# Two-layer encoder mixing three attention kinds with layer norm over two sequences

A Trainium2 kernel in raw Bass, and a series of changes to it. Each change is traced through the code, then its result is given.

Each trip of `Fori(0, DEPTH)` runs one layer over sequence 0 (4 tiles of 128 rows) and then sequence 1 (8 tiles): transposed input, projections, attention phases A, C and B, and the output projection with residual and layer norm. PE fills the eight PSUM banks, ACT makes high parts and activations, DVE makes low parts and normalisation statistics, Pool splits weights and adds the bias `qkC[:, 1, :]`, and SP moves data. `BankUses` numbers every use of a bank in a layer, so `bank_full` counts, and `bank_free` counts for all uses but `S`, `PT` and `fill`, order writers and readers. The counters `ln_stat`, `ln_sqrt`, `ln_coef`, `ln_norm`, `ln_gain` and `ln_out` pass each row tile from DVE to ACT and back twice, then to Pool and to SP's store, except that DVE itself adds the bias of sequence 1's last tile and signals `ln_last`. At the end of a layer SP waits for every count in `ends` and `last`, clears the semaphores, and releases the next layer with `layer_go`.

## The inputs

The reference program's inputs, by name, type and shape:

~~~text
x_prompt: float32 [1, 512, 1024]
x_sample: float32 [1, 1024, 1024]
ln_in_g: float32 [1024]
ln_in_b: float32 [1024]
t5_table: float32 [32, 8]
w_in: float32 [2, 1024, 2912]
w_uq: float32 [2, 192, 384]
q_norm_g: float32 [2, 192]
kv_norm_g: float32 [2, 128]
w_uk: float32 [2, 128, 256]
w_uv: float32 [2, 128, 256]
sink: float32 [2, 8]
rpb: float32 [2, 4, 15, 31]
w_out: float32 [2, 1024, 1024]
ln_g: float32 [2, 1024]
ln_b: float32 [2, 1024]
~~~

## The kernel

This version passes the check below. Parts that the changes do not touch are left out, as marked.

~~~python
from contextlib import ExitStack
import numpy as np
import concourse.bass as bass
from concourse import mybir
F32 = mybir.dt.float32
F32R = mybir.dt.float32r
BF16 = mybir.dt.bfloat16
ALU = mybir.AluOpType
ACT = mybir.ActivationFunctionType
AX = mybir.AxisListType
P = 128
DM = 1024
KC = DM // P
DEPTH = 2
SEQ_LEN = (512, 1024)
NTILES = tuple(n // P for n in SEQ_LEN)
TMAX = max(SEQ_LEN)
NTMAX = TMAX // P
ALPHA = (2 * DEPTH) ** 0.25
LN_EPS, RMS_EPS = 1e-5, 1e-6
BIG = 1e30
HD = 64
A_HEADS, A_KV = 8, 2
WINDOW, N_BUCKETS, MAX_DIST = 128, 32, 128
B_HEADS, NOPE, ROPE, Q_RANK, KV_RANK = 4, 64, 32, 192, 128
BD = NOPE + ROPE
C_HEADS, GRID_W, KH, KW = 4, 64, 8, 16
ROPE_THETA = 10000.0
A_SCALE, B_SCALE = HD ** -0.5, BD ** -0.5
WI_AQ, WI_AK, WI_AV, WI_BG = 0, 512, 640, 1632
WI_CQ, WI_CK, WI_CV, WI_CG = 1888, 2144, 2400, 2656
IN_W = 2912
H_AG, H_BG, H_CG, H_AV, H_BT, H_CV = 0, 512, 768, 1024, 1152, 1504
H_W = 1760
BT_KV, BT_KR = Q_RANK, Q_RANK + KV_RANK
UW = 256
IN_UNITS = ("ck", "aq0", "aq1", "ak", "cq", "t0", "t1", "t2", "t3", "t5", "t4", "t6")
UNITS = IN_UNITS + ("o0", "o1", "o2", "o3")
NU = len(UNITS)
TOKEN_UNITS = {
# ... lines 41 to 48 left out
WIN_COL = (0, 8, 24, 32)
WIN_TYPE = (0, 1, 1, 2)
TOEP_OFF = (0, -8, -16)
TOEP_ROWS, TOEP_COLS = 23, 64
class Numbered:
    def __init__(self, keys):
        self.number = {k: i + 1 for i, k in enumerate(keys)}
        self.total = len(self.number)
    def __getitem__(self, key):
        return self.number[key]
class BankUses:
    def __init__(self):
        self.taken, self.freed = [0] * 8, [0] * 8
        self.at = {}
    def take(self, key, bank):
        self.at[key] = (bank, self.taken[bank], self.freed[bank])
        self.taken[bank] += 1
        if key[0] not in ("S", "PT", "fill"):
            self.freed[bank] += 1
    def __getitem__(self, key):
        return self.at[key]
def a_units(s):
    return [("A", qt, kv, t) for t in range(4) for qt in range(NTILES[s]) for kv in range(A_KV)]
def c_units(s):
    return [("C", 2 * hp + h, 4 * rb + b) for rb in range(NTILES[s] // 4) for hp in range(2) for b in range(4)
            for h in range(2)]
def b_units(s):
    return [("B", qt, h) for qt in range(NTILES[s]) for h in range(B_HEADS)]
def units_of(phase, s):
    return {"A": a_units, "C": c_units, "B": b_units}[phase](s)
def key_tiles(u, s):
    if u[0] == "A":
        return min(u[1] + 2, NTILES[s]) - max(u[1] - 1, 0)
    if u[0] == "C":
        return 2 if s == 0 else 3
    return NTILES[s]
def halves_of(u, s):
    n = key_tiles(u, s)
    return [range(c, min(c + 4, n)) for c in range(0, n, 4)]
def feature_order(s, u):
    return [(c, j) for c in range(SEQ_LEN[s] // 512) for j in range(1 if u == "ak" else 2)]
def latent_order(s):
    NT = NTILES[s]
    return [x for t in range(NT + 2) for x in (("latT", t), ("bq", t - 2)) if 0 <= x[1] < NT]
def out_order(s):
    NT = NTILES[s]
    return [(u, t) for u in range(2) for t in range(NT)] + [(u, t) for t in range(NT) for u in (2, 3)]
# ... lines 96 to 104 left out
LAG_T, LAG_FIN = 2, 5
FILLERS = {"A": 8}
def encoder_kernel(nc, ins, y_out):
    (x_in, ln_in_g, ln_in_b, t5_table, w_in, w_uq, q_norm_g, kv_norm_g, w_uk, w_uv, sink, rpb,
     w_out, ln_g, ln_b, c_ident, c_onehot, c_pen, c_mask, c_cos, c_sin) = ins
    t5row = nc.dram_tensor("t5row", (A_HEADS, 512), F32, kind="Internal").ap()
    rpb_pad = nc.dram_tensor("rpb_pad", (DEPTH, C_HEADS, TOEP_ROWS, TOEP_COLS), F32, kind="Internal").ap()
    rpb_col = nc.dram_tensor("rpb_col", (C_HEADS, 3, 16, TOEP_ROWS, 32), F32, kind="Internal").ap()
    rpb_tile = nc.dram_tensor("rpb_tile", (2, C_HEADS, 3, P, 384), F32, kind="Internal").ap()
    cg_dram = nc.dram_tensor("cg_dram", (TMAX, 256), F32, kind="Internal").ap()
    cv_dram = nc.dram_tensor("cv_dram", (TMAX, 256), F32, kind="Internal").ap()
    ctx = ExitStack()
    def sb(name, shape, dt=F32, stack=None):
        return (stack or ctx).enter_context(nc.sbuf_tensor(name, shape, dt))
    def sem(name):
        return ctx.enter_context(nc.semaphore(name))
    with ctx:
# ... lines 122 to 153 left out
        with ExitStack() as st:
# ... lines 155 to 162 left out
            with ExitStack() as st2:
# ... lines 164 to 173 left out
                qB_lo = sb("qB_lo", [P, B_HEADS, TMAX], F32R, st2)
                qtok = sb("qtok", [P, NTMAX, B_HEADS * BD], F32, st2)
                rope_q = sb("rope_q", [P, 2, 4, B_HEADS * 16], F32, st2)
        with ExitStack() as st:
# ... lines 178 to 181 left out
        kB_lo = [w[:, 1].rearrange("p k n -> p (k n)").rearrange("p (h n) -> p h n", h=2) for w in (w_hi, w_lo)]
        t5_neg = hT[0:A_HEADS, 0, DM:DM + 512]
        pad_neg = hT[0:C_HEADS * TOEP_ROWS, 1, DM:DM + DEPTH * TOEP_COLS].rearrange("p (l c) -> p l c", l=DEPTH)
        psum = ctx.enter_context(nc.psum_tensor("psum", [P, 8, 512], F32))
        bank = [psum[:, b, :] for b in range(8)]
        S_WIDE = [(0, 1), (2, 3)]
        uses = BankUses()
        mm = [0]
        def take_mm(key):
            uses.take(key, mm[0] % 4)
            mm[0] += 1
        for s, NT in enumerate(NTILES):
            for t in range(NT):
                for hf in range(2):
                    uses.take(("xT", s, t, hf), 4 + (2 * t + hf) % 4)
            for u in IN_UNITS:
                if u in TOKEN_UNITS:
# ... lines 199 to 204 left out
            for ph in "ACB":
                if ph == "B":
                    for t in range(NT):
                        uses.take(("latT", s, t), 4 + t % 4)
                    for t in range(NT):
                        take_mm(("bq", s, t))
# ... lines 211 to 215 left out
                    for t in range(NT):
                        uses.take(("bqT", s, t), 6 + t % 2)
                U = units_of(ph, s)
                for kind, i in pe_steps(ph, s):
                    if kind == "fill":
                        uses.take(("fill", s, ph), 7)
                    elif kind == "S" and ph == "B" and s == 1:
                        for c in range(2):
                            uses.take(("S", s, U[i], c), S_WIDE[i % 2][c])
                    elif kind == "S":
                        uses.take(("S", s, U[i], 0), i % 4)
                    elif kind == "T":
                        for hf in range(len(halves_of(U[i], s))):
                            uses.take(("PT", s, U[i], hf), 4 + half_no % 2)
                            half_no += 1
                    elif i % 4 == 3:
                        uses.take(("O", s, ph, i // 4), 6 + o_no % 2)
                        o_no += 1
            for t in range(NT):
                for hf in range(2):
                    uses.take(("oT", s, t, hf), 4 + (2 * t + hf) % 4)
            for u, t in out_order(s):
                take_mm(("out", s, u, t))
        def halves(s, ph):
            return [(u, hf) for u in units_of(ph, s) for hf in range(len(halves_of(u, s)))]
# ... lines 241 to 246 left out
        def copied_by_act(s, u, hf):
            return half_index[s, (u, hf)] % 2 == 0
        all_units = [(s, u) for s in range(2) for ph in "ACB" for u in units_of(ph, s)]
        all_groups = [(s, ph, g) for s in range(2) for ph in "ACB" for g in range(len(units_of(ph, s)) // 4)]
        bank_full = [sem(f"bank{b}_full") for b in range(8)]
        bank_free = [sem(f"bank{b}_free") for b in range(8)]
        xin_loaded = [sem(f"xin{i}_loaded") for i in range(NTMAX)]
        w_loaded = [sem(f"w_half{i}_loaded") for i in range(2)]
        w_hi_done = [sem(f"w_half{i}_high") for i in range(2)]
# ... lines 256 to 272 left out
        lnp_loaded, y_stored = sem("lnp_loaded"), sem("y_stored")
        z_loaded = [sem(f"z{i}_loaded") for i in range(NTMAX)]
        ln_stat, ln_sqrt, ln_coef, ln_norm, ln_out = (sem("ln_" + n) for n in ("stat", "sqrt", "coef", "norm", "out"))
        ln_gain, ln_last, pre_gain, pre_gb = sem("ln_gain"), sem("ln_last"), sem("pre_gain"), sem("pre_gb")
        dve_step, pool_step = sem("dve_step"), sem("pool_step")
        layer_done, layer_go = sem("layer_done"), sem("layer_go")
# ... lines 279 to 296 left out
        biasC_no = Numbered([(s, u) for s in range(2) for u in c_units(s)])
        ln_no = Numbered([(s, t) for s in range(2) for t in range(NTILES[s])])
        qtok_no = lat_no = ln_no
        b_hi_no = Numbered([x for s in range(2) for x in [("latT", s, t) for t in range(NTILES[s])] +
                            [("bk", s, h, c) for h in range(B_HEADS) for c in range(SEQ_LEN[s] // 512)] +
                            [("bqT", s, t) for t in range(NTILES[s])]])
        def last_use(s, u):
            if u[0] == "o":
                return ("out", s, int(u[1]), NTILES[s] - 1)
            if u in TOKEN_UNITS:
                return (u, s, NTILES[s] - 1)
            return (u, s, 0 if u == "ak" else 1, SEQ_LEN[s] // 512 - 1)
        def weight_parts(i, hf):
# ... lines 310 to 316 left out
            return [(src[:, :, :, j, :], hi[:, :, j, :, :], lo[:, :, j, :, :]) for j in range(2)]
        def split_low(eng, s, i, hf):
            eng.wait_ge(w_hi_done[hf], split_no[s, UNITS[i]])
            for src, hi, lo in weight_parts(i, hf):
                last = eng.tensor_tensor(lo, src, hi.bitcast(F32), ALU.subtract)
            last.then_inc(w_split[hf], 1)
        def wait_full(eng, key):
            b, n, _ = uses[key]
            eng.wait_ge(bank_full[b], n + 1)
            return bank[b]
        def wait_read(eng, key):
            b, _, n = uses[key]
            eng.wait_ge(bank_free[b], n + 1)
        def wait_free(eng, key):
            b, _, n = uses[key]
            if n:
                eng.wait_ge(bank_free[b], n)
            return bank[b]
        def full(key):
            return bank_full[uses[key][0]]
        def free(key):
            return bank_free[uses[key][0]]
        def reversed_keys(ap, k0, n):
            return ap[:, 383 - k0:(383 - k0 - n) if k0 + n < 384 else None:-1]
        def b_scores(s, i):
            return psum[:, 2 * (i % 2):2 * (i % 2) + 2, :] if s else psum[:, i % 4:i % 4 + 1, :]
# ... lines 343 to 351 left out
        x_place = [qA[:, t, :] for t in range(4)] + [qkC[:, 2, :], qkC[:, 3, :], kA[:, :], qA[:, 0, :]]
        pre_bufs = [qA[:, t, :] for t in range(NTILES[0])] + [hT[:, t, 0:DM] for t in range(NTILES[1])]
        block = ctx.enter_context(nc.Block())
        def q_tile(t):
            return slice(t * P, (t + 1) * P)
        def win(ap, s, w):
            rb, b = divmod(w, 4)
            return ap.rearrange("p (r c) -> p r c", c=GRID_W)[:, 8 * rb:8 * rb + 8, 16 * b:16 * b + 16]
# ... lines 360 to 394 left out
        def _(pe):
# ... lines 396 to 399 left out
            def products(key, out, pairs):
                for n, (w, x) in enumerate(pairs):
                    last = nc.tensor.matmul(out, w, x, start=(n == 0), stop=(n == len(pairs) - 1))
                last.then_inc(full(key), 1)
# ... lines 404 to 412 left out
            def wait_parts(s, kind, t0):
                for t in (t0 + 2, t0 + 3):
                    for hf in range(2):
                        wait_read(pe, (kind, s, t, hf))
# ... lines 417 to 467 left out
            def keep_warm(s, ph):
                ps = wait_free(pe, ("fill", s, ph))
                for n in range(FILLERS[ph]):
                    last = nc.tensor.matmul(ps[:, 0:P], ident[:, :], ident[:, :], start=True, stop=True)
                last.then_inc(full(("fill", s, ph)), 1)
            def wait_copied(s, half):
                if copied_by_act(s, *half):
                    pe.wait_ge(pt_act, pt_act_no[s, half])
                else:
                    pe.wait_ge(pt_dve, pt_dve_no[s, half])
# ... lines 478 to 488 left out
            def values(s, i, u):
                okey = ("O", s, u[0], i // 4)
                b = uses[okey][0]
                if i % 4 == 0:
                    wait_free(pe, okey)
# ... lines 494 to 512 left out
                if i % 4 == 3:
                    last.then_inc(bank_full[b], 1)
            with pe.Fori(0, DEPTH) as layer:
                for s, NT in enumerate(NTILES):
                    def x_tiles(tiles):
                        for t in tiles:
                            if s:
                                pe.wait_ge(xin_loaded[t], 16)
                            transposes(s, "xT", t)
                    def rest_of_x(n):
                        if s and n in (1, 2):
                            x_tiles((2 * n + 2, 2 * n + 3))
                        if n % 2 == 0:
                            wait_parts(s, "xT", 2 * n)
# ... lines 527 to 534 left out
                    for ph in "ACB":
                        U = units_of(ph, s)
# ... lines 537 to 570 left out
        def _(act):
            def norm_rows(sems, buf, k):
                act.wait_ge(sems[2], k + 1)
                nc.scalar.activation(buf, buf, ACT.Identity, bias=ln_nm[:, k:k + 1], scale=ln_rs[:, k:k + 1]).then_inc(sems[3], 1)
            def norm_sqrt(sems, k):
                act.wait_ge(sems[0], k + 1)
                nc.scalar.activation(ln_sd[:, k:k + 1], ln_mv[:, k, 1:2], ACT.Sqrt, bias=eps[:, 0:1]).then_inc(sems[1], 1)
            def norm_steps(sems, bufs, k):
                for n, buf in enumerate(bufs):
                    norm_sqrt(sems, k + n)
                    if n:
                        norm_rows(sems, bufs[n - 1], k + n - 1)
            act.wait_ge(pre_mem, 2)
            def store_x(n):
                dst = y_out[0][0, n * P:(n + 1) * P, :] if n < 4 else y_out[1][0, (n - 4) * P:(n - 3) * P, :]
                act.wait_ge(pre_ln[4], n + 1)
                act.dma_start(dst, pre_bufs[n]).then_inc(pre_y, 16)
# ... lines 588 to 625 left out
            def pt_copy(s, u):
                for hf, chunks in enumerate(halves_of(u, s)):
                    if copied_by_act(s, u, hf):
                        ps = wait_full(act, ("PT", s, u, hf))
                        n = len(chunks) * P
                        nc.scalar.activation(pt_sb[:, half_index[s, (u, hf)] % 4, 0:n], ps[:, 0:n], ACT.Copy).then_inc(pt_act, 1)
            layer_ln = (ln_stat, ln_sqrt, ln_coef, ln_norm)
            def norm_last_rows(s):
                t, k = NTILES[s] - 1, ln_no[s, NTILES[s] - 1] - 1
                norm_sqrt(layer_ln, k)
                norm_rows(layer_ln, hT[:, t - 1, 0:DM], k - 1)
                norm_rows(layer_ln, hT[:, t, 0:DM], k)
            with act.Fori(0, DEPTH) as layer:
                pieces = [0, 0]
# ... lines 640 to 651 left out
                for s, NT in enumerate(NTILES):
# ... lines 653 to 698 left out
                    for ph in "ACB":
                        U = units_of(ph, s)
# ... lines 701 to 734 left out
                    split_high(s, NU - 1)
                    norm_steps(layer_ln, [hT[:, t, 0:DM] for t in range(NT - 1)], ln_no[s, 0] - 1)
                    if s:
                        norm_last_rows(s)
# ... lines 739 to 741 left out
        def _(dve):
            chain = [0, pre_step]
            def link(ins):
                chain[0] += 1
                ins.then_inc(chain[1], 1)
                dve.wait_ge(chain[1], chain[0])
            def norm_stats(sems, buf, k):
                nc.vector.bn_stats(ln_st[:, k, 0:6], buf[:, 0:512])
                link(nc.vector.bn_stats(ln_st[:, k, 6:12], buf[:, 512:1024]))
                nc.vector.bn_aggr(ln_mv[:, k, :], ln_st[:, k, :]).then_inc(sems[0], 1)
            def norm_coef(sems, k):
                dve.wait_ge(sems[1], k + 1)
                link(nc.vector.reciprocal(ln_rs[:, k:k + 1], ln_sd[:, k:k + 1]))
                nc.vector.tensor_scalar(ln_nm[:, k:k + 1], ln_mv[:, k, 0:1], ln_rs[:, k:k + 1], -1.0,
                                        ALU.mult, ALU.mult).then_inc(sems[2], 1)
            def norm_gain(norm, gain, buf, k):
                dve.wait_ge(norm, k + 1)
                nc.vector.tensor_tensor(buf, buf, qkC[:, 0, :], ALU.mult).then_inc(gain, 1)
            nc.vector.memset(eps[:, 0:1], LN_EPS).then_inc(pre_mem, 1)
            nc.vector.memset(eps[:, 1:2], RMS_EPS).then_inc(pre_mem, 1)
            for n in range(14):
# ... lines 763 to 774 left out
                if n > 1:
                    if n == 2:
                        dve.wait_ge(pre_gb, 16 * 2)
                    norm_gain(pre_ln[3], pre_gain, pre_bufs[n - 2], n - 2)
            chain[:] = [0, dve_step]
            def low_part(kind, s, t):
                for hf in range(2):
                    key = (kind, s, t, hf)
                    dve.wait_ge(x_hi_done, xh_no[kind, s, t, hf])
                    ps = bank[uses[key][0]]
                    if kind == "oT" and hf == 1:
                        parts = [(ps[:, 0:256].rearrange("p (c n) -> p c n", c=2), x_hi[:, 4:6, q_tile(t)], x_lo[:, 4:6, q_tile(t)])]
                        parts += [(ps[:, 256 + 128 * j:384 + 128 * j].rearrange("p (r c) -> p r c", c=16),
                                   win(x_hi[:, 6 + j, :], s, t), win(x_lo[:, 6 + j, :], s, t)) for j in range(2)]
                    else:
                        c = slice(4 * hf, 4 * hf + 4)
                        parts = [(ps.rearrange("p (c n) -> p c n", c=4), x_hi[:, c, q_tile(t)], x_lo[:, c, q_tile(t)])]
                    for whole, hi, lo in parts:
                        last = nc.vector.tensor_tensor(lo, whole, hi.bitcast(F32), ALU.subtract)
                    last.then_inc(free(key), 1)
# ... lines 795 to 819 left out
            def pt_copy(s, u):
                for hf, chunks in enumerate(halves_of(u, s)):
                    if not copied_by_act(s, u, hf):
                        ps = wait_full(dve, ("PT", s, u, hf))
                        n = len(chunks) * P
                        nc.vector.tensor_copy(pt_sb[:, half_index[s, (u, hf)] % 4, 0:n], ps[:, 0:n]).then_inc(pt_dve, 1)
            def group_rinv(s, ph, g):
                u = units_of(ph, s)[4 * g + 3]
                j = unit_index[s, u] - 3
                dve.wait_ge(probs_done, probs_no[s, u])
                nc.vector.reciprocal(rinv[:, j:j + 4], psums[:, j:j + 4]).then_inc(rinv_done, 1)
            def group_out(s, ph, g):
                dve.wait_ge(gate_scaled, group_no[s, ph, g])
                ps = wait_full(dve, ("O", s, ph, g))
                dst = gate_slice(s, ph, g)
                nc.vector.tensor_tensor(dst, ps[:, 0:256].rearrange("p (q k n) -> p q k n", q=2, k=2), dst,
                                        ALU.mult).then_inc(free(("O", s, ph, g)), 1)
            def norm_tail(s):
                k, t = ln_no[s, NTILES[s] - 1] - 1, NTILES[s] - 1
                norm_coef((ln_stat, ln_sqrt, ln_coef), k)
                for back in (2, 1, 0):
                    norm_gain(ln_norm, ln_gain, hT[:, t - back, 0:DM], k - back)
            with dve.Fori(0, DEPTH) as layer:
                for s, NT in enumerate(NTILES):
                    for t in range(NT):
                        low_part("xT", s, t)
                        if s == 0 and t == 2:
                            split_low(dve, s, 0, 1)
                    if s:
                        norm_tail(0)
                        split_low(dve, s, 1, 1)
                    else:
                        split_low(dve, s, 1, 1)
                        dve.wait_ge(sink_loaded, 16)
                        link(nc.vector.tensor_scalar(nsink[:, :], sink_in[:, :], -1.0, None, ALU.mult))
                    for i, u in enumerate(IN_UNITS):
                        if i:
                            split_low(dve, s, i + 1, 1)
                        if u not in TOKEN_UNITS:
                            continue
# ... lines 860 to 897 left out
                    for ph in "ACB":
                        U = units_of(ph, s)
                        if ph == "A":
                            dve.wait_ge(biasA0_loaded, 16)
                        if ph == "B":
                            for t in range(NT):
                                key = ("latT", s, t)
                                dve.wait_ge(b_hi_done, b_hi_no[key])
                                dve.wait_ge(lat_done, lat_no[s, t])
                                src = bank[uses[key][0]][NOPE:BD, 3 * P:4 * P].unsqueeze(1).broadcast_to([ROPE, 2, P])
                                for k, lo in enumerate(kB_lo):
                                    last = nc.vector.tensor_tensor(lo[NOPE:BD, :, q_tile(t)], src,
                                                                   kB_hi[NOPE:BD, 2 * k:2 * k + 2, q_tile(t)].bitcast(F32), ALU.subtract)
                                last.then_inc(free(key), 1)
                            for h in range(B_HEADS):
                                for c in range(SEQ_LEN[s] // 512):
                                    key = ("bk", s, h, c)
                                    dve.wait_ge(b_hi_done, b_hi_no[key])
                                    tok = slice(512 * c, 512 * (c + 1))
                                    nc.vector.tensor_tensor(kB_lo[h // 2][0:NOPE, h % 2, tok], bank[uses[key][0]][0:NOPE, :],
                                                            kB_hi[0:NOPE, h, tok].bitcast(F32), ALU.subtract).then_inc(free(key), 1)
                            for t in range(NT):
# ... lines 920 to 922 left out
                            for t in range(NT):
                                key = ("bqT", s, t)
                                dve.wait_ge(b_hi_done, b_hi_no[key])
                                nc.vector.tensor_tensor(qB_lo[0:BD, :, q_tile(t)],
                                                        bank[uses[key][0]][0:BD, :].rearrange("p (h n) -> p h n", h=4),
                                                        qB_hi[0:BD, :, q_tile(t)].bitcast(F32), ALU.subtract).then_inc(free(key), 1)
                        for i in range(len(U) + LAG_FIN):
# ... lines 930 to 939 left out
                    for n, t in out_order(s):
                        key = ("out", s, n, t)
                        if t == 0 and n in (1, 2):
                            split_low(dve, s, len(IN_UNITS) + n + 1, 1)
                        if (n, t) == (0, 2):
                            split_low(dve, s, NU - 3, 1)
                        if n == 0:
                            dve.wait_ge(z_loaded[t], 16 * (1 + (s if t < NTILES[0] else 0)))
                        ps = wait_full(dve, key)
                        z = hT[:, t, n * UW:(n + 1) * UW]
                        nc.vector.scalar_tensor_tensor(out=z, in0=z, scalar=ALPHA, in1=ps[:, 0:UW], op0=ALU.mult,
                                                       op1=ALU.add).then_inc(free(key), 1)
                        if n == 3:
                            for m in (2, 3):
                                wait_read(dve, ("out", s, m, t))
                            k = ln_no[s, t] - 1
                            norm_stats((ln_stat, ln_sqrt, ln_coef), hT[:, t, 0:DM], k)
                            if t:
                                norm_coef((ln_stat, ln_sqrt, ln_coef), k - 1)
                            if 1 < t < NT - 1:
                                norm_gain(ln_norm, ln_gain, hT[:, t - 2, 0:DM], k - 2)
                    if s:
                        norm_tail(s)
                        dve.wait_ge(ln_gain, ln_no[s, NT - 1])
                        last = hT[:, NT - 1, 0:DM]
                        nc.vector.tensor_tensor(last, last, qkC[:, 1, :], ALU.add).then_inc(ln_last, 1)
                dve.sem_inc(layer_done, 1)
                dve.wait_ge(layer_go, layer + 1)
            totals["dve_step"] = chain[0]
        @block.gpsimd
        def _(pool):
            chain = [0]
            def link(ins):
                chain[0] += 1
                ins.then_inc(pool_step, 1)
                pool.wait_ge(pool_step, chain[0])
            nc.gpsimd.memset(pad_sb[:, :, :], 0.0).then_inc(pre_pool, 1)
            def norm_bias(gain, out_sem, buf, k):
                pool.wait_ge(gain, k + 1)
                nc.gpsimd.tensor_tensor(buf, buf, qkC[:, 1, :], ALU.add).then_inc(out_sem, 1)
            pool.wait_ge(pre_gb, 16 * 2)
            for n in range(12):
                norm_bias(pre_gain, pre_ln[4], pre_bufs[n], n)
            for n in (9, 10, 11):
                pool.wait_ge(pre_ln[4], n + 1)
                pool.dma_start(y_out[1][0, (n - 4) * P:(n - 3) * P, :], pre_bufs[n]).then_inc(pre_y_last, 16)
            with pool.Fori(0, DEPTH) as layer:
                def rotate(x, c, sn, tmp, done):
                    x1, x2 = x
                    a, b, d, e = tmp
                    nc.gpsimd.tensor_tensor(a, x1, c, ALU.mult)
                    nc.gpsimd.tensor_tensor(b, x2, sn, ALU.mult)
                    nc.gpsimd.tensor_tensor(d, x2, c, ALU.mult)
                    link(nc.gpsimd.tensor_tensor(e, x1, sn, ALU.mult))
                    nc.gpsimd.tensor_tensor(x1, a, b, ALU.subtract)
                    nc.gpsimd.tensor_tensor(x2, d, e, ALU.add).then_inc(done, 1)
                def scale_gates(s, ph, g):
                    j = unit_index[s, units_of(ph, s)[4 * g]]
                    pool.wait_ge(rinv_done, group_no[s, ph, g])
                    dst = gate_slice(s, ph, g)
                    nc.gpsimd.tensor_tensor(dst, dst, rinv[:, j:j + 4].rearrange("p (q k) -> p q k", q=2).unsqueeze(3).broadcast_to([P, 2, 2, 64]),
                                            ALU.mult).then_inc(gate_scaled, 1)
                def bias_rows(s, tiles):
                    for t in tiles:
                        norm_bias(ln_gain, ln_out, hT[:, t, 0:DM], ln_no[s, t] - 1)
                for s, NT in enumerate(NTILES):
                    for i in range(len(IN_UNITS)):
                        split_low(pool, s, i, 0)
                        if s and i == 0:
                            split_low(pool, s, 0, 1)
                            bias_rows(0, range(NTILES[0] - 3, NTILES[0]))
                    pool.wait_ge(bt_scaled, s + 1)
                    rotate((hT[:, 0:NT, H_BT + BT_KR:H_BT + BT_KR + 16], hT[:, 0:NT, H_BT + BT_KR + 16:H_BT + BT_KR + 32]),
                           cos[:, 0:NT, :], sin[:, 0:NT, :], [rope_k[:, k, 0:NT, :] for k in range(4)], rope_k_done)
                    split_low(pool, s, len(IN_UNITS), 0)
                    for g in range(len(a_units(s)) // 4):
                        scale_gates(s, "A", g)
                    pool.wait_ge(mask_loaded, 16 * (s + 1))
                    pool.wait_ge(cg_loaded, 16 * 8 * sum(NTILES[:s + 1]) // 4)
                    U = c_units(s)
                    for i in range(len(U) + 3):
                        if i < len(U):
                            _, h, w = U[i]
                            rb, b = divmod(w, 4)
                            n = key_tiles(U[i], s) * P
                            slot = h // 2
                            if i % 8 == 0:
                                pool.wait_ge(toep_loaded[slot], 16 * (rb + 1 + s))
                            if i >= 3:
                                pool.wait_ge(score_done, score_no[s, U[i - 3]])
                            nc.gpsimd.tensor_tensor(biasC[:, i % 3, 0:n], maskC[:, 4 * s + w, 0:n].bitcast(BF16),
                                                    reversed_keys(toep[:, slot, 3 * (h % 2) + WIN_TYPE[b], :], 0, n), ALU.add).then_inc(biasC_done, 1)
                        if i >= 6 and (i - 6) % 4 == 0:
                            scale_gates(s, "C", (i - 6) // 4)
                    for t in range(NT):
                        wait_read(pool, ("bq", s, t))
                        q = qtok[:, t, :].rearrange("p (h n) -> p h n", h=4)
                        c, sn = (a[:, t, :].unsqueeze(1).broadcast_to([P, 4, 16]) for a in (cos, sin))
                        tmp = [rope_q[:, t % 2, k, :].rearrange("p (h n) -> p h n", h=4) for k in range(4)]
                        rotate((q[:, :, NOPE:NOPE + 16], q[:, :, NOPE + 16:BD]), c, sn, tmp, rope_q_done)
                    for g in range(len(b_units(s)) // 4):
                        scale_gates(s, "B", g)
                    for i in range(len(IN_UNITS) + 1, NU):
                        split_low(pool, s, i, 0)
                    pool.wait_ge(lnp_loaded, 32 * (s + 1))
                    bias_rows(s, range(NT - 1 if s else NT - 3))
                pool.sem_inc(layer_done, 1)
                pool.wait_ge(layer_go, layer + 1)
            totals["pool_step"] = chain[0]
        @block.sync
        def _(sp):
            def spread(src, n):
                return bass.AP(src.tensor, src.offset, [[0, P], [1, n]])
            for n in range(12):
                if n == NTILES[0]:
                    sp.dma_start(qkC[:, 0, :], spread(ln_in_g, DM)).then_inc(pre_gb, 16)
                    sp.dma_start(qkC[:, 1, :], spread(ln_in_b, DM)).then_inc(pre_gb, 16)
                src = x_in[0][0, n * P:(n + 1) * P, :] if n < 4 else x_in[1][0, (n - 4) * P:(n - 3) * P, :]
                sp.dma_start(pre_bufs[n], src).then_inc(pre_x[n], 16)
            for dst, src in ((ident, c_ident), (onehot, c_onehot), (pen, c_pen), (t5_sb, t5_table), (cos, c_cos), (sin, c_sin)):
                sp.dma_start(_all(dst), src).then_inc(pre_const, 16)
# ... lines 1061 to 1065 left out
            with sp.Fori(0, DEPTH) as layer:
                wi = w_in[layer].rearrange("(k p) n -> p k n", p=P)
                wo = w_out[layer].rearrange("(k p) n -> p k n", p=P)
                def load_unit(s, i, hf):
                    u = UNITS[i]
                    if (s, i) != (0, 0):
                        sp.wait_ge(w_split[hf], split_no[s, u] - 1)
                    k = slice(4 * hf, 4 * hf + 4)
                    if u[:2] == "aq":
                        for kv in range(A_KV):
                            c = WI_AQ + P * int(u[2]) + 256 * kv
                            sp.dma_start(w_stage[:, hf, :, P * kv:P * kv + P], wi[:, k, c:c + P]).then_inc(w_loaded[hf], 16)
                        return
                    if u[0] == "o":
                        src = wo[:, k, UW * int(u[1]):UW * int(u[1]) + UW]
                    elif u == "ak":
                        src = wi[:, k, WI_AK:WI_AK + P]
                    else:
                        c = {"cq": WI_CQ, "ck": WI_CK}.get(u) or TOKEN_UNITS[u][0]
                        src = wi[:, k, c:c + UW]
                    sp.dma_start(w_stage[:, hf, :, 0:src.shape[-1]], src).then_inc(w_loaded[hf], 16)
                def load_x(s, t):
                    sp.dma_start(x_place[t], y_out[s][0, q_tile(t), :]).then_inc(xin_loaded[t], 16)
                def store_y(s, tiles):
                    for t in tiles:
                        sp.wait_ge(*((ln_last, 1) if (s, t) == (1, NTILES[1] - 1) else (ln_out, ln_no[s, t])))
                        sp.dma_start(y_out[s][0, q_tile(t), :], hT[:, t, 0:DM]).then_inc(y_stored, 16)
                sp.dma_start(sink_in[:, :], sink[layer].unsqueeze(0).broadcast_to([P, A_HEADS])).then_inc(sink_loaded, 16)
                def spread_columns(h):
                    for ty in range(3):
                        src = rpb_pad[layer][h].rearrange("r c -> (r c)")
                        src = bass.AP(src.tensor, src.offset + 1 - TOEP_OFF[ty], [[1, 16], [TOEP_COLS, TOEP_ROWS], [1, 32]])
                        sp.dma_start(rpb_col[h, ty], src).then_inc(rpb_spread, 16)
                def spread_rows(h):
                    for rt in range(2):
                        for ty in range(3):
                            base = (h * 3 + ty) * 16 * TOEP_ROWS * 32
                            src = bass.AP(rpb_col.tensor, base + (0, 4)[rt] * 32, [[32, 8], [TOEP_ROWS * 32, 16], [1, 384]])
                            sp.dma_start(rpb_tile[rt, h, ty].rearrange("(r c) n -> r c n", c=16), src).then_inc(rpb_spread, 16)
                for s, NT in enumerate(NTILES):
                    T = SEQ_LEN[s]
                    if s == 0:
                        load_unit(s, 0, 0)
                        load_unit(s, 0, 1)
                    else:
                        wait_full(sp, ("xT", s, 0, 1))
                        load_x(s, NT - 1)
                    for i in range(1, len(IN_UNITS)):
                        load_unit(s, i, 0)
                        load_unit(s, i, 1)
                        if s and i == 1:
                            store_y(0, range(NTILES[0] - 3, NTILES[0]))
                        if s == 0 and 1 <= i <= 4:
                            if i == 1:
                                sp.wait_ge(pre_scr, 16 * DEPTH)
                            spread_columns(i - 1)
                        if s == 0 and i == 4:
                            sp.wait_ge(pre_t5, 16)
                            sp.dma_start(biasA0[:, :, :], bass.AP(t5row.tensor, 0, [[1, P], [512 * 4, 2], [1, 384]])
                                         ).then_inc(biasA0_loaded, 16)
                        if s == 0 and 5 <= i <= 8:
                            if i == 5:
                                sp.wait_ge(rpb_spread, 16 * 3 * C_HEADS)
                            spread_rows(i - 5)
                    for b in range(4):
                        wait_read(sp, ("t5", s, NT - 1 - b))
                    sp.dma_start(cv_dram[0:T, :].rearrange("(t p) n -> p t n", p=P), hT[:, 0:NT, H_CV:H_CV + 256]).then_inc(cv_stored, 16)
# ... lines 1133 to 1144 left out
                    def load_toep(k):
                        h = 2 * (k % 2)
                        sp.dma_start(toep[:, k % 2, :, :], rpb_tile[k // 2, h:h + 2].rearrange("h y p n -> p (h y) n")
                                     ).then_inc(toep_loaded[k % 2], 16)
# ... lines 1149 to 1157 left out
                    G = T // 256
# ... lines 1159 to 1177 left out
                    else:
                        sp.wait_ge(y_stored, 16 * NTILES[0])
                    for t in range(NTMAX - 1 if s == 0 else NTILES[0]):
                        load_x(1 - s, t)
                    sp.dma_start(qkC[:, 0, :], ln_g[layer].unsqueeze(0).broadcast_to([P, DM])).then_inc(lnp_loaded, 16)
                    sp.dma_start(qkC[:, 1, :], ln_b[layer].unsqueeze(0).broadcast_to([P, DM])).then_inc(lnp_loaded, 16)
                    for t in range(NT):
                        wait_full(sp, ("oT", s, t, 1))
                        sp.dma_start(hT[:, t, 0:DM], y_out[s][0, q_tile(t), :]).then_inc(z_loaded[t], 16)
                    for i in (NU - 2, NU - 1):
                        load_unit(s, i, 0)
                        load_unit(s, i, 1)
                    if s == 0:
                        load_unit(1, 0, 0)
                        load_unit(1, 0, 1)
                    store_y(s, range(NT - 3))
                ends = [(xin_loaded[t], 16 * (2 if t < NTILES[0] else 1)) for t in range(NTMAX)]
                ends += [(w_loaded[hf], 16 * sum(weight_pieces(u) for u in UNITS) * 2) for hf in range(2)]
                ends += [*((x, split_no.total) for x in w_hi_done + w_split), (lat_done, lat_no.total), (b_hi_done, b_hi_no.total), (x_hi_done, xh_no.total), (silu_done, gate_no.total),
                         (bt_ms, 2), (bt_sqrt, 2), (bt_scaled, 2), (rope_k_done, 2), (rope_q_done, qtok_no.total), (sink_loaded, 16),
                         *((x, 32) for x in biasA_loaded), (biasA0_loaded, 16), (mask_loaded, 32), (toep_loaded[0], 48), (toep_loaded[1], 48), (cv_stored, 32),
                         (cg_stored, 32), (cg_loaded, 16 * 24),
                         (vwin_loaded, 16 * 32), (bw_loaded, 16 * 14), (biasC_done, biasC_no.total), (score_done, score_no.total),
                         (probs_done, probs_no.total), (pt_act, pt_act_no.total), (pt_dve, pt_dve_no.total),
                         (rpb_spread, 16 * 9 * C_HEADS), (rinv_done, group_no.total), (gate_scaled, group_no.total), (lnp_loaded, 64)]
                ends += [(z_loaded[t], 16 * (2 if t < NTILES[0] else 1)) for t in range(NTMAX)]
                ends += [(bank_full[b], uses.taken[b]) for b in range(8)] + [(bank_free[b], uses.freed[b]) for b in range(8)]
                for x, n in ends + [(ln_sqrt, ln_no.total)]:
                    sp.wait_ge(x, n)
                for x, _ in ends:
                    sp.sem_clear(x)
                store_y(1, range(NTILES[1] - 3, NTILES[1]))
                last = [(x, ln_no.total) for x in (ln_stat, ln_sqrt, ln_coef, ln_norm, ln_gain)]
                last += [(ln_out, ln_no.total - 1), (ln_last, 1), (pool_step, totals["pool_step"]), (dve_step, totals["dve_step"]),
                         (layer_done, 4)]
                for x, n in last:
                    sp.wait_ge(x, n)
                for x, _ in last:
                    sp.sem_clear(x)
                sp.wait_ge(y_stored, 16 * 12)
                sp.sem_clear(y_stored)
                sp.sem_inc(layer_go, 1)
def weight_pieces(u):
    return 2 if u[:2] == "aq" else 1
def _all(t):
    return t[:, :, :] if len(t.shape) == 3 else t[:, :]
def t5_buckets():
    rel = np.arange(-WINDOW, WINDOW + 1)
    nb = N_BUCKETS // 2
    exact = nb // 2
    n = np.abs(rel)
    nf = np.maximum(n, 1).astype(np.float32)
    large = exact + (np.log(nf / np.float32(exact)) / np.float32(np.log(MAX_DIST / exact)) * np.float32(nb - exact)).astype(np.int32)
    return np.where(rel > 0, nb, 0) + np.where(n < exact, n, np.minimum(large, nb - 1))
def constants():
# ... lines 1233 to 1251 left out
    ang = np.arange(TMAX, dtype=np.float32)[:, None] * freq[None, :]
    tab = [f(ang.astype(np.float64)).astype(np.float32).reshape(NTMAX, P, half).transpose(1, 0, 2).copy() for f in (np.cos, np.sin)]
    return {"c_ident": ident, "c_onehot": onehot, "c_pen": pen, "c_mask": bits, "c_cos": tab[0], "c_sin": tab[1]}
_INS = ["ln_in_g", "ln_in_b", "t5_table", "w_in", "w_uq", "q_norm_g", "kv_norm_g", "w_uk", "w_uv", "sink", "rpb",
        "w_out", "ln_g", "ln_b"]
def kernel(**inputs):
# ... lines 1258 to 1262 left out
    def dram_in(name, a):
        a = np.ascontiguousarray(a)
        arrays[name] = a
        return nc.dram_tensor(name, a.shape, mybir.dt.from_np(a.dtype), kind="ExternalInput").ap()
# ... lines 1267 to 1269 left out
    y_out = [nc.dram_tensor(f"y{s}", (1, n, DM), F32, kind="ExternalOutput").ap() for s, n in enumerate(SEQ_LEN)]
# ... lines 1271 to 1274 left out
~~~

## The check

Each version is built for the chip and then run in the instruction-level simulator with its race detector on. The run must end, and the outputs must be finite and agree with the reference within bounds. A version can fail by a data race (a PSUM bank conflict among them), a semaphore race, a deadlock, NaN or inf, wrong values, a read of memory that it has not written, or a refusal by the build. The simulator fills memory that was never written with NaN and refuses most reads of bytes that still belong to an earlier tile.

## Change 1, to the kernel above

This one passes the check and is taken as given; a later change starts from it.

~~~diff
--- before.py
+++ after.py
@@ -837,10 +837,12 @@
             def norm_tail(s):
                 k, t = ln_no[s, NTILES[s] - 1] - 1, NTILES[s] - 1
                 norm_coef((ln_stat, ln_sqrt, ln_coef), k)
-                for back in (2, 1, 0):
-                    norm_gain(ln_norm, ln_gain, hT[:, t - back, 0:DM], k - back)
+                norm_gain(ln_norm, ln_gain, hT[:, t - 1, 0:DM], k - 1)
+                norm_gain(ln_norm, ln_gain, hT[:, t, 0:DM], k)
             with dve.Fori(0, DEPTH) as layer:
                 for s, NT in enumerate(NTILES):
+                    if s:
+                        split_low(dve, s, 0, 1)
                     for t in range(NT):
                         low_part("xT", s, t)
                         if s == 0 and t == 2:
@@ -956,7 +958,7 @@
                             norm_stats((ln_stat, ln_sqrt, ln_coef), hT[:, t, 0:DM], k)
                             if t:
                                 norm_coef((ln_stat, ln_sqrt, ln_coef), k - 1)
-                            if 1 < t < NT - 1:
+                            if t > 1:
                                 norm_gain(ln_norm, ln_gain, hT[:, t - 2, 0:DM], k - 2)
                     if s:
                         norm_tail(s)
@@ -1006,8 +1008,7 @@
                     for i in range(len(IN_UNITS)):
                         split_low(pool, s, i, 0)
                         if s and i == 0:
-                            split_low(pool, s, 0, 1)
-                            bias_rows(0, range(NTILES[0] - 3, NTILES[0]))
+                            bias_rows(0, (NTILES[0] - 2, NTILES[0] - 1))
                     pool.wait_ge(bt_scaled, s + 1)
                     rotate((hT[:, 0:NT, H_BT + BT_KR:H_BT + BT_KR + 16], hT[:, 0:NT, H_BT + BT_KR + 16:H_BT + BT_KR + 32]),
                            cos[:, 0:NT, :], sin[:, 0:NT, :], [rope_k[:, k, 0:NT, :] for k in range(4)], rope_k_done)
@@ -1042,7 +1043,7 @@
                     for i in range(len(IN_UNITS) + 1, NU):
                         split_low(pool, s, i, 0)
                     pool.wait_ge(lnp_loaded, 32 * (s + 1))
-                    bias_rows(s, range(NT - 1 if s else NT - 3))
+                    bias_rows(s, range(NT - 1 if s else NT - 2))
                 pool.sem_inc(layer_done, 1)
                 pool.wait_ge(layer_go, layer + 1)
             totals["pool_step"] = chain[0]
@@ -1114,7 +1115,7 @@
                         load_unit(s, i, 0)
                         load_unit(s, i, 1)
                         if s and i == 1:
-                            store_y(0, range(NTILES[0] - 3, NTILES[0]))
+                            store_y(0, (NTILES[0] - 2, NTILES[0] - 1))
                         if s == 0 and 1 <= i <= 4:
                             if i == 1:
                                 sp.wait_ge(pre_scr, 16 * DEPTH)
@@ -1190,8 +1191,9 @@
                     if s == 0:
                         load_unit(1, 0, 0)
                         load_unit(1, 0, 1)
-                    store_y(s, range(NT - 3))
-                ends = [(xin_loaded[t], 16 * (2 if t < NTILES[0] else 1)) for t in range(NTMAX)]
+                    store_y(s, range(NT - 2))
+                ends = [(bank_full[b], uses.taken[b]) for b in range(8)] + [(bank_free[b], uses.freed[b]) for b in range(8)]
+                ends += [(xin_loaded[t], 16 * (2 if t < NTILES[0] else 1)) for t in range(NTMAX)]
                 ends += [(w_loaded[hf], 16 * sum(weight_pieces(u) for u in UNITS) * 2) for hf in range(2)]
                 ends += [*((x, split_no.total) for x in w_hi_done + w_split), (lat_done, lat_no.total), (b_hi_done, b_hi_no.total), (x_hi_done, xh_no.total), (silu_done, gate_no.total),
                          (bt_ms, 2), (bt_sqrt, 2), (bt_scaled, 2), (rope_k_done, 2), (rope_q_done, qtok_no.total), (sink_loaded, 16),
@@ -1206,7 +1208,7 @@
                     sp.wait_ge(x, n)
                 for x, _ in ends:
                     sp.sem_clear(x)
-                store_y(1, range(NTILES[1] - 3, NTILES[1]))
+                store_y(1, (NTILES[1] - 2, NTILES[1] - 1))
                 last = [(x, ln_no.total) for x in (ln_stat, ln_sqrt, ln_coef, ln_norm, ln_gain)]
                 last += [(ln_out, ln_no.total - 1), (ln_last, 1), (pool_step, totals["pool_step"]), (dve_step, totals["dve_step"]),
                          (layer_done, 4)]
~~~

## Change 2, to the kernel above

~~~diff
--- before.py
+++ after.py
@@ -1042,7 +1042,7 @@
                     for i in range(len(IN_UNITS) + 1, NU):
                         split_low(pool, s, i, 0)
                     pool.wait_ge(lnp_loaded, 32 * (s + 1))
-                    bias_rows(s, range(NT - 1 if s else NT - 3))
+                    bias_rows(s, range(NT - 1 if s else NT - 2))
                 pool.sem_inc(layer_done, 1)
                 pool.wait_ge(layer_go, layer + 1)
             totals["pool_step"] = chain[0]
~~~

The change makes Pool's end-of-sequence `bias_rows` call for sequence 0 cover two tiles instead of one, leaving the later call and the stores as they are. Two things are to be checked: whether each `hT` tile gets `qkC[:, 1, :]` added exactly once, and whether `ln_gain` for tile 1 can arrive without work that needs Pool's next `split_low` calls.

Pool's call at the end of sequence 0 now runs over `range(NT - 2)`, tiles 0 and 1. The call in sequence 1 still runs over `range(NTILES[0] - 3, NTILES[0])`, tiles 1, 2 and 3. Tile 1 would receive `qkC[:, 1, :]` twice, a fault of values, but Pool never reaches that later call.

For tile 1, `pool.wait_ge(gain, k + 1)` has k = 1 and asks `ln_gain` for 2. In DVE's output loop `1 < t < NT - 1` with NT = 4 admits only t = 2, so `ln_gain` stands at 1. The second increment is in `norm_tail(0)`, behind all eight `low_part("xT", s, t)` of sequence 1.

Tile 4's low part waits for `x_hi_done`, hence for the transpose in `rest_of_x(1)`. By its number n = 1 that comes after `rest_of_x(0)` and the first `ck` group, on the columns of tiles 0 to 3. This group needs the low weights that Pool writes in `split_low(pool, s, i, 0)` and `split_low(pool, s, 0, 1)` at s = 1, behind the parked bias. Pool waits for DVE, DVE for PE, PE for Pool: the run cannot end.

Verdict: it deadlocks.

Result: the version deadlocked.

~~~text
DeadlockException: Deadlock detected!
simulate(): machine quiescent with 40 timeline(s) still parked — deadlock:
  core 0 I-10089: parked on SemWait { wait: SyncWait { sync_type: semaphore, id: 132, ant_name: Some("x_hi_done"), wait_mode: sem_ge_imm, wait_value: Some(25), wait_reg: None }, receive_overhead_ns: 7 }
  core 0 I-10091: parked on DeviceAcquire { device: Engine { engine: DVE, component: WAIT_STAGE }, role: OTHER, parts: DeviceParts { mask: 65535, mode: 0 } }
  core 0 I-10093: parked on DeviceAcquire { device: Engine { engine: DVE, component: WAIT_STAGE }, role: OTHER, parts: DeviceParts { mask: 65535, mode: 0 } }
  core 0 I-10095: parked on DeviceAcquire { device: Engine { engine: DVE, component: WAIT_STAGE }, role: OTHER, parts: DeviceParts { mask: 65535, mode: 0 } }
[cut]
~~~

## Change 3, on top of change 1

~~~diff
--- before.py
+++ after.py
@@ -1203,8 +1203,7 @@
                          (probs_done, probs_no.total), (pt_act, pt_act_no.total), (pt_dve, pt_dve_no.total),
                          (rpb_spread, 16 * 9 * C_HEADS), (rinv_done, group_no.total), (gate_scaled, group_no.total), (lnp_loaded, 64)]
                 ends += [(z_loaded[t], 16 * (2 if t < NTILES[0] else 1)) for t in range(NTMAX)]
-                ends += [(bank_full[b], uses.taken[b]) for b in range(8)] + [(bank_free[b], uses.freed[b]) for b in range(8)]
-                for x, n in ends + [(ln_sqrt, ln_no.total)]:
+                for x, n in ends:
                     sp.wait_ge(x, n)
                 for x, _ in ends:
                     sp.sem_clear(x)
~~~

The change removes the second listing of `bank_full` and `bank_free` from `ends`, and the `ln_sqrt` wait that preceded the clears. Two things are to be checked: whether every wait on the bank semaphores, DVE's last `wait_read` included, has passed before `sem_clear` reaches them, and whether the entries at the front of `ends` still wait for all bank increments.

`ln_sqrt` reaches 12 through ACT's `norm_sqrt` of the last tile, which needs `ln_stat` at 12. DVE gives that after its `wait_read(dve, ("out", s, m, t))` at t = 7, so the removed wait kept the clears behind that read. Another line does so too. Before `ends`, SP's `store_y(s, range(NT - 2))` at s = 1 waits for tile 5 with `ln_out` at 4 + 6 = 10. The tenth `ln_out` is Pool's bias of tile 5, behind `ln_gain` 10. The tenth `ln_gain` is DVE's `norm_gain` at t = 7, where k - 2 = 9, and it stands after both `wait_read` calls of that pass. DVE has therefore passed them before SP waits on anything in `ends`.

`ends` opens with `(bank_full[b], uses.taken[b])` and `(bank_free[b], uses.freed[b])` for eight banks each, the same pairs as the dropped line. The first loop waits for all of these totals before the second loop clears anything, so no bank increment is outstanding. `ln_sqrt` is still awaited at 12 in `last`, before its own clear.

Verdict: it passes the check.

Result: the version passed the check.

## Change 4, on top of change 3

~~~diff
--- before.py
+++ after.py
@@ -1043,7 +1043,7 @@
                     for i in range(len(IN_UNITS) + 1, NU):
                         split_low(pool, s, i, 0)
                     pool.wait_ge(lnp_loaded, 32 * (s + 1))
-                    bias_rows(s, range(NT - 1 if s else NT - 2))
+                    bias_rows(s, range(NT - 1 if s else NT - 3))
                 pool.sem_inc(layer_done, 1)
                 pool.wait_ge(layer_go, layer + 1)
             totals["pool_step"] = chain[0]
~~~

The change shortens Pool's end-of-sequence `bias_rows` range for sequence 0 from two tiles to one. Two things are to be checked: whether the two `bias_rows` calls for sequence 0 together cover every tile, so that `ln_out` reaches each count that `store_y` awaits, and whether the `ln_out` count awaited for tile 1 implies that tile 1's own bias is added.

Pool's call at the end of sequence 0 now runs over `range(NT - 3)`, tile 0 alone. The call under `if s and i == 0:` covers `(NTILES[0] - 2, NTILES[0] - 1)`, tiles 2 and 3. No line adds the bias to tile 1, and `ln_out` stands at 1 after tile 0. SP's `store_y(s, range(NT - 2))` at s = 0 needs 1 for tile 0, then `ln_no[0, 1]` = 2 for tile 1.

The second increment of `ln_out` is now tile 2's, behind `ln_gain` 3. DVE's output loop gives two, for tiles 0 and 1; the third is in `norm_tail(0)`, after eight `low_part("xT", s, t)` of sequence 1. Tile 7's low part waits for `x_hi_done`, so for PE's transpose behind `pe.wait_ge(xin_loaded[t], 16)`. In sequence 0 SP loads only tiles 0 to 6; tile 7 is `load_x(s, NT - 1)` in sequence 1, behind the parked store.

SP waits for Pool, Pool for DVE, DVE for PE, PE for SP. A count of 2 would also not imply tile 1's bias, but that wrong store is never issued.

Verdict: it deadlocks.

Result: the version deadlocked.

~~~text
DeadlockException: Deadlock detected!
simulate(): machine quiescent with 34 timeline(s) still parked — deadlock:
  core 0 I-10105: parked on SemWait { wait: SyncWait { sync_type: semaphore, id: 132, ant_name: Some("x_hi_done"), wait_mode: sem_ge_imm, wait_value: Some(31), wait_reg: None }, receive_overhead_ns: 7 }
  core 0 I-10107: parked on DeviceAcquire { device: Engine { engine: DVE, component: WAIT_STAGE }, role: OTHER, parts: DeviceParts { mask: 65535, mode: 0 } }
  core 0 I-10109: parked on DeviceAcquire { device: Engine { engine: DVE, component: WAIT_STAGE }, role: OTHER, parts: DeviceParts { mask: 65535, mode: 0 } }
  core 0 I-10111: parked on DeviceAcquire { device: Engine { engine: DVE, component: WAIT_STAGE }, role: OTHER, parts: DeviceParts { mask: 65535, mode: 0 } }
[cut]
~~~
